# A change to a kernel

A Trainium2 kernel in raw Bass. Each change is traced through the code before it is run; then its result is given, and at the end why.

## The inputs

From the reference program:

~~~python
D_MODEL = 1024
BATCH = 1
SEQ = 256
DEPTH = 2
N_A = DEPTH // 2
N_B = DEPTH - N_A
CONV_W = 3
N_HEADS = 8
HEAD_DIM = D_MODEL // N_HEADS
BLOCK = 256
TOPK = 3
Q_CHUNK = 32
ROT_DIM = HEAD_DIM // 4
ROPE_THETA = 500000.0
MEM_LEN = 256
MEM_HEADS = 4
MEM_HEAD_DIM = D_MODEL // MEM_HEADS
D_FF = ((8 * D_MODEL + 3 * 256 - 1) // (3 * 256)) * 256
EPS = 1e-6
DEPTH_2 = 1
DN_HEADS = 8
DN_HEAD_DIM = 128
DN_WIDTH = DN_HEADS * DN_HEAD_DIM
CONV_K = 5
CHUNK = 64
MLA_HEADS = 8
Q_LORA = 512
KV_LORA = 256
NOPE_DIM = 128
ROPE_DIM = 64
V_DIM = 128
QK_DIM = NOPE_DIM + ROPE_DIM
MLA_WIDTH = MLA_HEADS * V_DIM
ROPE_THETA_2 = 10000.0
Q_BLOCK = 128
N_EXPERTS = 16
CAPACITY_FACTOR = 2
D_EXPERT = 1024
N_BRANCHES = 2
N_MOD = 6
IN_SPLITS = (3 * DN_WIDTH,
             DN_WIDTH,
             2 * DN_HEADS,
             2 * DN_HEADS,
             Q_LORA,
             KV_LORA,
             ROPE_DIM,
             N_BRANCHES * D_MODEL)
N_IN = sum(IN_SPLITS)
def setup_inputs(seed=0):
    out = dict(first_inputs(seed))
    for name, value in second_inputs(seed + 1).items():
        if name != "x":
            out[name + "_2"] = value
    return out
def setup_inputs(seed=0):
    import zlib
    import numpy as np
    out = dict(_drawn_inputs(seed))
    spreads = {}
    factors = {'norm_mem': 8.0,
     'norm_memkv': 8.0,
     'norm_ffn': 3.278,
     'norm_final': 2.714,
     'kv_norm': 8.0,
     'b_mod_2': 4.165,
     'g_mix_2': 5.612,
     'a_log_2': 2.745,
     'dn_o_gain_2': 8.0,
     'q_gain_2': 8.0,
     'w_uq_2': 3.131,
     'kv_gain_2': 8.0,
     'g_ffn_2': 5.005}
    for name, (base, spread) in spreads.items():
        noise = np.random.default_rng([zlib.crc32(name.encode()), seed]).standard_normal(out[name].shape)
        drawn = base * np.exp(spread * noise) if base else spread * noise
        out[name] = __import__('jax').numpy.asarray(drawn.astype(out[name].dtype))
    for name, factor in factors.items():
        out[name] = (out[name] * factor).astype(out[name].dtype)
    return out
~~~

## The kernel

This version passes the check below. Parts that the changes do not touch are left out, as marked.

~~~python
import math
import concourse.bass as bass
import numpy as np
from concourse import mybir
ALU = mybir.AluOpType
ACT = mybir.ActivationFunctionType
F32 = mybir.dt.float32
F32R = mybir.dt.float32r
I32 = mybir.dt.int32
AX_X = mybir.AxisListType.X
P = 128
EPS = 1e-6
RING = 4
LANDED = 2 * 16
AHEAD = 2
CHUNK_W = 2048
BANK = 512
SEQ = 256
D = 1024
KT = D // P
# ... lines 21 to 42 left out
    def do(self, fn, *after):
        self.n += 1
        def run(e):
            for sem, value in after:
                e.wait_ge(sem, value)
            fn(e).then_inc(self.sem, 1)
        self.ops.append(run)
        return (self.sem, self.n)
    def raw(self, fn):
        self.ops.append(fn)
class Chain:
    def __init__(self, e, sem, base):
        self.e, self.sem, self.base, self.k = e, sem, base, 0
    def link(self, ins):
        self.k += 1
        ins.then_inc(self.sem, 1)
        self.e.wait_ge(self.sem, self.base + self.k)
# ... lines 60 to 64 left out
def build(nc, A, out):
    sbuf_at = {}
    top = [0]
    def place(name, shape, dt, offset=None):
        size = 4 * int(np.prod(shape[1:]))
        if offset is None:
            offset = top[0]
            top[0] += (size + 31) // 32 * 32
        sbuf_at[name] = offset
        return nc.alloc_sbuf_tensor_at(name, list(shape), dt, offset=BASE + offset)
    BASE = (nc.sbuf_base + 63) // 64 * 64
    S = {n: nc.alloc_semaphore(n) for n in (
        "pe_done", "act_done", "dve_done", "pool_done", "sp_done",
        "pe_chain", "act_chain", "dve_chain", "pool_chain",
        "hi_ready", "lo_ready", "chunk_used", "act_evac", "dve_evac")}
# ... lines 80 to 86 left out
    G = [sums_at[:, b * BANK:(b + 1) * BANK] for b in range(4)]
    X = [nc.alloc_psum_tensor(f"bank{b}", [P, BANK], F32) for b in range(4)]
    raw = [place(f"w_raw{s}", [P, CHUNK_W], F32) for s in range(RING)]
    whi = [place(f"w_hi{s}", [P, CHUNK_W], F32R) for s in range(RING)]
    wlo = [place(f"w_lo{s}", [P, CHUNK_W], F32R, offset=sbuf_at[f"w_raw{s}"]) for s in range(RING)]
# ... lines 92 to 98 left out
    swap1 = place("swap1", [ROT, ROT], F32)
    rope1 = place("rope1", [ROT, 2, SEQ], F32)
    rope2 = place("rope2", [P, 2, SEQ], F32)
    x = place("x", [P, TT, D], F32)
    h_hi = place("h_hi", [P, KT, SEQ], F32R)
    h_lo = place("h_lo", [P, KT, SEQ], F32R)
# ... lines 105 to 110 stand in the diff
        n = 0
        evac_a = 4
        evac_v = 4
        tiles = None
        bank = 0
    st = Stream()
    def all_used():
        return (S["chunk_used"], RING + st.n)
# ... lines 119 to 123 left out
    def finish(rows_done, rows):
        stored = nc.alloc_semaphore("stored")
        waits = [all_used(), dve_evacs(), act_evacs(), (S["pool_done"], pool.n)]
# ... lines 127 to 152 left out
    def halves(parts):
        if len(parts) == 2:
            return parts
        (dst, src), = parts
# ... lines 157 to 161 left out
    def load_chunks(n, source, base, beside=None):
        def run(e):
            def one(c, u):
# ... lines 165 to 169 left out
                if beside and c in beside:
                    beside[c](e)
            if beside:
# ... lines 173 to 184 left out
    def lo_split(e, m, slot):
# ... lines 186 to 188 left out
        e.tensor_tensor(wlo[slot][:, 0:w], raw[slot][:, 0:w], whi[slot][:, 0:w].bitcast(F32),
                        ALU.subtract).then_inc(S["lo_ready"], 1)
# ... lines 191 to 204 left out
    def first_lo_half(j):
        hs = slice(j * CHUNK_W // 2, (j + 1) * CHUNK_W // 2)
        def run(e):
            e.wait_ge(S["hi_ready"] if j else first_halves_hi, 1)
            ins = e.tensor_tensor(wlo[0][:, hs], raw[0][:, hs], whi[0][:, hs].bitcast(F32), ALU.subtract)
# ... lines 210 to 212 left out
    def gemm(n, source, pe_chunk, act_chunk=None, dve_chunk=None, ready=(), act_ready=(),
             dve_ready=(), follow=AHEAD, act_links=0, dve_links=0, banks_of=None, width=CHUNK_W,
# ... lines 215 to 224 left out
        free = [list(bank_free[(b0 + c) % RING]) for c in range(RING)]
        for c in range(max(0, n - RING), n):
            bank_free[(b0 + c) % RING] = [(evac, e0 + c + 1)]
        def run_pe(e):
            for sem, value in ready:
# ... lines 230 to 252 left out
        def runner(split, chunk, waits, sem, evbase, links, chain):
            def run(e, only=None):
                def one(c, u):
                    splits(e, c, u, split)
                    if chunk is not None:
# ... lines 258 to 261 left out
                        ch = Chain(e, chain[0], chain[1] + c * links)
                        chunk(e, c, (u + b0) % RING, ch).then_inc(sem, 1)
# ... lines 264 to 289 left out
    def chunk_in_parts(source, parts, bk=None, act_chunk=None, dve_chunk=None, act_ready=(), dve_ready=(), dve_links=0, by_dve=False, split_at=0, beside=None, apart=False, late_split=False):
# ... lines 291 to 297 left out
        free = list(bank_free[bk])
# ... lines 299 to 310 left out
        def run_last(e):
            parts[-1](e, bk, slot).then_inc(S["chunk_used"], 1)
# ... lines 313 to 319 left out
        def run_dve(e):
# ... lines 321 to 323 left out
            dve_chunk(e, 0, bk, Chain(e, S["dve_chain"], links)).then_inc(S["dve_evac"], 1)
# ... lines 325 to 347 left out
    def cols(W, width=256, first=0):
        K = W.shape[0]
        v = W.rearrange("(k p) n -> p k n", p=P)
        k = K // P
        def source(c, slot):
            return [(slot[:, 0:k * width].rearrange("p (k n) -> p k n", k=k),
                     v[:, :, bass.ds(c * width + first, width)])]
        return source
    def fm_chunk(bh, bl, width=256, kts=KT):
        fs = width // P
        def chunk(e, c, u, slot):
            by_tile = st.tiles is not None
            for f, k in ([(f, k) for k in range(kts) for f in range(fs)] if by_tile else
# ... lines 361 to 365 left out
                end = k == kts - 1 and (f == fs - 1 or not by_tile)
# ... lines 367 to 372 left out
    def tm_chunk(bh, bl, width=256, kts=KT):
        def chunk(e, c, u, slot):
            for t in range(TT):
                dst = G[u][:, t * width:(t + 1) * width]
                for k in range(kts):
                    if t == 0:
                        wait_tile(e, k)
                    xs = slice(t * P, (t + 1) * P)
                    w0, w1 = whi[slot][:, k * width:(k + 1) * width], wlo[slot][:, k * width:(k + 1) * width]
                    e.matmul(dst, bh[:, k, xs], w0, start=(k == 0), stop=False)
                    e.matmul(dst, bh[:, k, xs], w1, start=False, stop=False)
                    ins = e.matmul(dst, bl[:, k, xs], w0, start=False, stop=(k == kts - 1))
            return ins
        return chunk
# ... lines 387 to 418 left out
    def copy_fm(dst):
        flat = dst.rearrange("p k t -> p (k t)")
        return lambda e, c, u, ch: e.activation(flat[:, bass.ds(c * BANK, BANK)], G[u][:, :], ACT.Copy)
    def copy_tm(dst, width=256, first=0):
        return lambda e, c, u, ch: e.activation(
            dst[:, :, bass.ds(first + c * width, width)],
            G[u][:, 0:TT * width].rearrange("p (t n) -> p t n", t=TT), ACT.Copy)
    def add_tm(dst, width=256):
        def chunk(e, c, u, ch):
            d = dst[:, :, bass.ds(c * width, width)]
            return e.tensor_tensor(d, d, G[u][:, :].rearrange("p (t n) -> p t n", t=TT), ALU.add)
        return chunk
# ... lines 431 to 437 left out
    V1 = r
    vrow = place("vrow", [P, 3, P], F32, offset=F0 + 32832)
    def col(name, k=0):
        return vcol[:, vat[name] + k:vat[name] + k + 1]
    misc = nc.alloc_semaphore("vectors_in")
    mix_in = nc.alloc_semaphore("first_gain_in")
    x_in = nc.alloc_semaphore("x_in")
    pos_in = nc.alloc_semaphore("positions_in")
    ang = place("ang", [P, 4, SEQ], F32, offset=sbuf_at["a_hi"] + 16384)
    pos_f = place("pos_f", [P, 2, SEQ], F32, offset=sbuf_at["a_hi"] + 20480)
    angles = place("angles", [P, 4, SEQ], F32, offset=sbuf_at["a_lo"] + 16384)
    pos_i = place("pos_i", [P, 2, SEQ], I32, offset=sbuf_at["a_lo"] + 20480)
    def load_x(e):
        e.dma_start(x[:, :, :], A["x"][0].rearrange("(t p) d -> p t d", p=P)).then_inc(x_in, 16)
    sp.raw(load_x)
    act.raw(lambda e: e.dma_start(vrow[0:16, 0, :], A["norm_mix"].rearrange("a (k p) -> (a k) p", p=P)).then_inc(mix_in, 16))
    def load_vectors(e):
        for n_, k_ in VROWS[1:]:
# ... lines 456 to 492 left out
    def rstd_rows(src, ready, width, half=None, by_act=False):
# ... lines 494 to 496 left out
        a_ = dve.do(lambda e: e.tensor_tensor_reduce(
            out=xn[:, 0, 0:width], in0=src[:, 0, :], in1=src[:, 0, :], scale=1.0, scalar=0.0,
            op0=ALU.mult, op1=ALU.add, accum_out=ss[:, 0:1]), *ready)
        b_ = act.do(lambda e: e.activation(xn[:, 1, 0:width], src[:, 1, :], ACT.Square,
                                           accum_out=ss[:, 1:2]), *(half or ready))
# ... lines 502 to 512 left out
    def norm_rows(src, ready, half=None, by_act=False):
        rs, t = rstd_rows(src, ready, D, half, by_act)
        t0 = dve.do(lambda e: e.tensor_scalar(xn[:, 0, :], src[:, 0, :], rs[:, 0:1], None, ALU.mult), t)
        t1 = act.do(lambda e: e.activation(xn[:, 1, :], src[:, 1, :], ACT.Copy, scale=rs[:, 1:2]), t)
        return [t0, t1]
    def turn_rows(src, ready, by_pair=None):
        toks = []
        for j in range(KT // 2):
            w = list(ready) + (by_pair[j] if by_pair else []) + [t_id] + ([xfree[j]] if xfree[j] else [])
# ... lines 522 to 530 left out
    def split_features(toks, gain, free, into=None, behind=None, behind_pair=None):
        tls = []
        to_hi, to_lo = into or (h_hi, h_lo)
        for j in range(KT // 2):
            tp = toks[j]
            pair = [(2 * j + kk, X[j][:, kk * SEQ:(kk + 1) * SEQ]) for kk in range(2)]
            for k, xj in pair:
                th = act.do(lambda e, k=k, xj=xj: e.activation(to_hi[:, k, :], xj, ACT.Copy, scale=gain(k)),
                            tp, *free, *([behind[k]] if behind else []))
            for k, xj in pair:
                tl = dve.do(lambda e, k=k, xj=xj: e.scalar_tensor_tensor(
                    out=to_lo[:, k, :], in0=xj, scalar=gain(k), in1=to_hi[:, k, :].bitcast(F32),
                    op0=ALU.mult, op1=ALU.subtract), th)
            xfree[j] = tl
            tls += [tl, tl]
# ... lines 546 to 549 left out
    def split_biased(toks, gain, bias, free, whole):
# ... lines 551 to 555 left out
        def by_act(j):
            for k in (2 * j, 2 * j + 1):
                whole_at[j] = xfree[j] = act.do(lambda e, k=k: e.activation(
                    whole[:, j, k % 2, :], X[j][:, k % 2 * SEQ:(k % 2 + 1) * SEQ], ACT.Identity, bias=bias(k), scale=gain(k)), toks[j])
# ... lines 560 to 569 left out
        for j in range(KT // 2):
            tl = dve.do(lambda e, j=j: e.tensor_tensor(
                h_lo[:, 2 * j:2 * j + 2, :], whole[:, j, :, :], h_hi[:, 2 * j:2 * j + 2, :].bitcast(F32), ALU.subtract), hi_at[j])
            tls += [tl, tl]
        tiles_of[tls[-1]] = tls
        return tls[-1]
    def norm_to_features(src, ready, gain, free, vector=None):
        rows = norm_rows(src, ready)
        if vector is not None:
# ... lines 579 to 585 stand in the diff
        first_q = [0] * 2 if causal is None else [m * P for m in range(2)]
        def scores(h):
            b = h % 2
            w = list(ready(h) if callable(ready) else ready) + ([xfree[b]] if xfree[b] else []) + ([t_soft[h - 2]] if h >= 2 else [])
            tok = None
            for t_ in range(TT):
                tok = pe.do(lambda e, h=h, t_=t_, b=b: score(e, h, t_, X[b][:, t_ * SEQ:t_ * SEQ + keys_of[t_]]), *w)
                w = []
            return tok
        def softmax(h, ts):
# ... lines 596 to 599 left out
            p3 = pbuf[b]
            wfree = [t_pt[h - 2]] if h >= 2 else []
            if causal is not None:
                src = p3[:, :, :]
                tms = [dve.do(lambda e, t_=t_, n=keys_of[t_]: e.tensor_tensor(
                    p3[:, t_, 0:n], s3[:, t_, 0:n], causal[:, t_, 0:n], ALU.add), ts, *wfree, *ready) for t_ in range(TT)]
# ... lines 606 to 611 left out
            t = dve.do(lambda e: e.tensor_scalar(nb, mx, -scale, None, ALU.mult), t)
            for t_ in range(TT):
                te = act.do(lambda e, t_=t_, n=keys_of[t_]: e.activation(
                    p3[:, t_, 0:n], src[:, t_, 0:n], ACT.Exp, bias=nb[:, t_:t_ + 1], scale=scale,
# ... lines 616 to 622 left out
        def turn(h, tp):
            b = h % 2
            w = [tp] + ([xfree[2]] if xfree[2] else []) + [t_id]
            for m in range(2):
                for t_ in range(first_q[m] // P, TT):
                    tok = pe.do(lambda e, m=m, t_=t_, b=b: e.transpose(
                        X[2][:, m * SEQ + t_ * P:m * SEQ + (t_ + 1) * P],
                        pbuf[b][:, t_, m * P:(m + 1) * P], ident[:, :]), *w)
                    w = []
            t_pt[h] = tok
            w = [t_pv[h - 1]] if h >= 1 else []
            if causal is None:
                tc = act.do(lambda e: e.activation(ptbuf[:, :, :], X[2][:, :].rearrange("p (m q) -> p m q", m=2),
                                                   ACT.Copy), tok, *w)
            else:
                flat = ptbuf[:, :, :].rearrange("p m q -> p (m q)")
                for m in range(2):
                    cs = slice(m * SEQ + first_q[m], (m + 1) * SEQ)
                    tc = act.do(lambda e, cs=cs: e.activation(flat[:, cs], X[2][:, cs], ACT.Copy), tok, *w)
            xfree[2] = tc
            return tc
        def values(h, tc):
            in_G = second is not None and h % 2 == 0
            to = G[second] if in_G else X[3]
            w = [tc, *bank_free[second]] if in_G else [tc] + ([xfree[3]] if xfree[3] else [])
            for d in range(kts):
                for m in range(2):
                    f0 = (h * kts + d) * P
                    tok = pe.do(lambda e, d=d, m=m, f0=f0, q=first_q[m]: e.matmul(
                        to[:, d * SEQ + q:(d + 1) * SEQ], v[:, m, f0:f0 + P], ptbuf[:, m, q:SEQ],
                        start=(m == 0), stop=(m == 1)), *w)
# ... lines 654 to 662 stand in the diff
            else:
                xfree[3] = tl
            return tl
        tls = []
        def by_parts():
            tp = {h: softmax(h, scores(h)) for h in range(2)}
            next(parts, None)
            for h in range(heads):
                tc = turn(h, tp[h])
                if h + 2 < heads:
                    tp[h + 2] = softmax(h + 2, scores(h + 2))
                next(parts, None)
                if h == heads - 1:
                    modulate_folded(vector)
                tl = values(h, tc)
                tls.extend([tl] * kts)
            return tl
        def by_heads():
            ts = scores(0)
            tp = softmax(0, ts)
            for h in range(heads):
                if h + 1 < heads:
                    ts = scores(h + 1)
                if h == 0 and "first" in beside:
                    beside["first"]()
                if h in ahead:
                    ahead[h]()
                tc = turn(h, tp)
                if h + 1 < heads:
                    tp = softmax(h + 1, ts)
                if h in beside:
                    beside[h]()
                tl = values(h, tc)
                tls.extend([tl] * kts)
                if h in behind:
                    behind[h]()
            return tl
        tl = by_parts() if parts else by_heads()
        tiles_of[tl] = tls
        xfree[0] = xfree[1] = t_soft[heads - 1]
        return tl
    xn_rope = place("xn_rope", [P, KT, SEQ], F32, offset=sbuf_at["xn"])
# ... lines 705 to 708 left out
    pb0 = place("pb0", [P, TT, SEQ], F32, offset=F0 + 32832)
    pb1 = place("pb1", [P, TT, SEQ], F32, offset=F0 + 34880)
    ptb = place("ptb", [P, 2, SEQ], F32, offset=F0 + 38976)
# ... lines 712 to 716 left out
    causal = place("causal", [P, TT, SEQ], F32, offset=F0 + 36928)
# ... lines 718 to 731 left out
    t_z0 = pool.do(lambda e: e.memset(zT[:, :, 0:CONV1 - 1], 0.0))
# ... lines 733 to 743 left out
        free = list(bank_free[3]) + [t_cw] if j == 0 else []
# ... lines 745 to 778 left out
        free = list(bank_free[3])
# ... lines 780 to 792 left out
    t = pool.do(lambda e: e.memset(causal[:, :, :], 0.0))
    for t_ in range(TT):
        t = pool.do(lambda e, t_=t_: e.affine_select(
            out=causal[:, t_, :], in_=causal[:, t_, :], compare_op=ALU.is_ge, fill=-1e30,
# ... lines 797 to 810 left out
    first_lo_half(0)
    turned = turn_rows(xn, rows)
    unread_identity(3)
    th = split_features(turned, lambda k: col("norm_mix", k), [t_gain], behind_pair={0: lambda: first_lo_half(1)})
    first_split(1)
    t = t_swap
    for j in range(2):
        tp_ = pool.do(lambda e, j=j: e.tensor_copy(pos_f[:, j, :], pos_i[:, j, :]), (pos_in, 48))
        t = pool.do(lambda e, j=j: e.tensor_scalar(ang[:, 0, :], pos_f[:, j, :], invf[:, j:j + 1], None, ALU.mult), tp_, t)
        for q, shift in ((0, 0.25), (1, 0.0)):
            t = pool.do(lambda e, s_=shift: e.tensor_scalar(ang[:, 1, :], ang[:, 0, :], 1.0 / TWO_PI, s_, ALU.mult, ALU.add), t)
            t = pool.do(lambda e: e.tensor_scalar(ang[:, 2, :], ang[:, 1, :], ROUND, None, ALU.add), t)
            t = pool.do(lambda e: e.tensor_scalar(ang[:, 1, :], ang[:, 2, :], -ROUND, None, ALU.add), t)
            for part, (a_, b_) in zip((TP1, TP2, TP3), ((0, 2), (2, 3), (3, 2))):
                t = pool.do(lambda e, p_=part, b_=b_: e.tensor_scalar(ang[:, b_, :], ang[:, 1, :], -p_, None, ALU.mult), t)
                t = pool.do(lambda e, a_=a_, b_=b_: e.tensor_tensor(ang[:, b_, :], ang[:, b_, :], ang[:, a_, :], ALU.add), t)
            t = pool.do(lambda e, s_=shift: e.tensor_scalar(ang[:, 3, :], ang[:, 2, :], s_ * TWO_PI, 3.1415925, ALU.add, ALU.min), t)
            t = pool.do(lambda e, j=j, q=q: e.tensor_scalar(angles[:, 2 * j + q, :], ang[:, 3, :], -3.1415925, None, ALU.max), t)
    t_ang = t
    W = A["conv_w_in"][0]
    def copy_bc(first):
        return lambda e, c, u, ch: e.activation(bc_flat[:, (first + c) * BANK:(first + c + 1) * BANK], G[u][:, :], ACT.Copy)
    gemm(4, cols(W), fm_chunk(h_hi, h_lo), act_chunk=copy_bc(0), ready=[th])
# ... lines 834 to 841 left out
    t_vcol = xfree[0] = dve.do(lambda e: e.tensor_copy(vcol[:, 128:248], V0[:, 128:248]))
    t = act.do(lambda e: e.activation(csil[:, :], vcol[:, vat["c_2"]:vat["c_2"] + KT], ACT.Silu), t_vcol)
    t_cw = dve.do(lambda e: e.tensor_copy(cw[:, :, 32:33], csil[:, :].rearrange("p (k a) -> p k a", a=1)), t, t_cw0)
    mem_rows = norm_rows(mem, [(mem_in, 16), th], by_act=True)
    gemm(4, cols(W, first=D), fm_chunk(h_hi, h_lo), act_chunk=copy_bc(4))
    t_bc = act_evacs()
    def conv_chunk(e, c, u, ch):
        k0 = 2 * c
        z2 = zT[:, k0:k0 + 2, CONV1 - 1:PADZ]
        ch.link(e.tensor_tensor(z2, G[u][:, :].rearrange("p (k t) -> p k t", k=2), cT[:, k0:k0 + 2, :], ALU.mult))
        for w in range(CONV1):
            for k in (k0, k0 + 1):
                y = cT[:, k, :]
                wc = vcol[:, vat["conv_w"] + w * KT + k:vat["conv_w"] + w * KT + k + 1]
                if w == 0:
                    ins = e.tensor_scalar(y, zT[:, k, 0:SEQ], wc, None, ALU.mult)
                else:
                    ins = e.scalar_tensor_tensor(out=y, in0=zT[:, k, w:w + SEQ], scalar=wc, in1=y,
                                                 op0=ALU.mult, op1=ALU.add)
# ... lines 861 to 871 stand in the diff
         dve_ready=[t_bc, t_z0, t_vcol])
    t_conv_out = dve_evacs()
    tiles_of[t_conv_out] = [(S["dve_evac"], ev0 + k // 2 + 1) for k in range(KT)]
    gemm(4, cols(A["mem_w_kv"][0]), fm_chunk(*h2), act_chunk=copy_fm(kT), ready=[t_memkv], act_ready=[t_conv_out],
         beside={j: mod_load(1, j) for j in range(4)})
# ... lines 877 to 883 stand in the diff
        x_ready = dve_evacs()
        rows = norm_rows(x, [x_ready])
        if l == 0:
            gemm(2, cols(W, first=D), tm_chunk(*features), act_chunk=copy_tm(vv), act_ready=[x_ready])
        else:
            gemm(1, cols(W, first=D + 512), tm_chunk(*features), act_chunk=copy_tm(vv, first=512), act_ready=[x_ready],
                 beside={0: mod_load(4, 0)})
        tx = split_features(turn_rows(xn, rows), lambda k: col("norm_mem", 8 * l + k), [all_used()], into=into)
        if l == 0:
            gemm(2, cols(W, first=D + 512), tm_chunk(*features), act_chunk=copy_tm(vv, first=512))
        else:
            gemm(1, cols(W, first=D + 768), tm_chunk(*features), act_chunk=copy_tm(vv, first=768), beside={0: mod_load(4, 1)})
        gemm(3, cols(A["mem_w_q"][l]), fm_chunk(*into), act_chunk=copy_fm(qT), ready=[tx], act_ready=[tx],
             beside={j: mod_load(4, 2 + j) for j in range(2)} if l else None,
# ... lines 898 to 900 left out
        last_queries = chunk_in_parts(cols(A["mem_w_q"][l], first=768), [fm_part(*into, f) for f in range(2)], late_split=True,
                                      act_chunk=lambda e, c, u, ch: e.activation(
                                          qT[:, 6:8, :], G[u][:, :].rearrange("p (k t) -> p k t", k=2), ACT.Copy))
        def score(e, h, t_, dst):
            for k in (2 * h, 2 * h + 1):
                ins = e.matmul(dst, qT[:, k, t_ * P:(t_ + 1) * P], key(k), start=(k == 2 * h), stop=(k == 2 * h + 1))
            return ins
        value_bank = next(b for b in ((st.bank + 3) % RING, (st.bank + 2) % RING) if b != 3)
# ... lines 909 to 915 stand in the diff
        tx = norm_to_features(x, [dve_evacs()], lambda k: col("norm_ffn", 8 * l + k), [all_used()], vector=(2, 5)[l])
        W = A["ffn_w_gu"][l].rearrange("(k p) (h n) -> p k h n", p=P, h=2)
        def source(c, slot):
            dst = slot[:, :].rearrange("p (k h n) -> p k h n", k=KT, h=2)
            return [(dst[:, :, h, :], W[:, :, h, bass.ds(c * P, P)]) for h in range(2)]
        ta = act_evacs()
        def act_silu(e, c, u, ch):
# ... lines 923 to 925 left out
        def dve_gate(e, c, u, ch):
            e.wait_ge(S["act_evac"], ea0 + c + 1)
            pr = prod_g[:, u % 2, :]
            ch.link(e.tensor_tensor(pr, silu_g[:, u % 2, :], G[u][:, SEQ:2 * SEQ], ALU.mult))
            ch.link(e.tensor_copy(a_hi[:, bass.ds(c, 1), :], pr.rearrange("p (a t) -> p a t", a=1)))
            return e.tensor_tensor(a_lo[:, bass.ds(c, 1), :], pr.rearrange("p (a t) -> p a t", a=1),
                                   a_hi[:, bass.ds(c, 1), :].bitcast(F32), ALU.subtract)
        gemm(FT, source, fm_chunk(h_hi, h_lo), act_chunk=act_silu, dve_chunk=dve_gate, dve_links=2,
             ready=[tx], act_ready=[tx], dve_ready=[tx], beside={5: load_late} if l else None)
# ... lines 935 to 940 left out
        for b in DOWN_BANKS:
            t_, hf = b // 2, b % 2
            xs = x[:, t_, hf * BANK:(hf + 1) * BANK]
            tok = dve.do(lambda e, b=b, xs=xs: e.tensor_tensor(xs, xs, G[b][:, :], ALU.add), done[b])
            bank_free[b] = [tok]
            if after_bank:
                after_bank(t_, hf, xs, tok)
            if b == 3:
                half = [tok]
        return tok, half, extra
# ... lines 951 to 953 left out
    def down(n, source, beside, held):
        n0 = down_n["n"]
        down_n["n"] += 4
        free = [list(w) for w in bank_free]
        all_gated = dve_evacs()
        def chunk(e, c, u, slot):
# ... lines 960 to 962 left out
            for kb in ([(kk, b) for b in DOWN_BANKS for kk in range(2)] if last else
# ... lines 964 to 969 left out
                for t_ in (b // 2,):
                    for hf in (b % 2,):
# ... lines 972 to 974 left out
                        xh, xl = a_hi[:, k, t_ * P:(t_ + 1) * P], a_lo[:, k, t_ * P:(t_ + 1) * P]
# ... lines 976 to 981 left out
        gemm_straight(n, source, chunk, beside, held)
        done = {b: (down_bank, 3 * (n0 // 4) + i + 1) for i, b in enumerate(DOWN_BANKS[:3])}
        done[DOWN_BANKS[3]] = all_used()
        return done
    def gemm_straight(n, source, chunk, beside, held=0):
        base = st.n
        load_chunks(n, source, base, beside)
# ... lines 989 to 994 left out
        def ahead(split, n):
# ... lines 996 to 998 left out
        act.raw(ahead(hi_split, n))
        dve.raw(ahead(lo_split, n - held))
        st.n += n
    def rope_fm(buf, tiles, tab, swap, rows, ready, tmp, first=0, between=None):
# ... lines 1003 to 1005 left out
        for j in range(n):
            kk = min(2, tiles - 2 * j)
            b = (first + j) % 4
            w = list(ready) + ([xfree[b]] if xfree[b] else [])
# ... lines 1010 to 1012 left out
            td = dve.do(lambda e, b=b, cs=cs, kk=kk: e.tensor_tensor(
                tf[:, cs].rearrange("p (k t) -> p k t", k=kk),
                X[b][0:rows, 0:kk * SEQ].rearrange("p (k t) -> p k t", k=kk),
                tab[:, 1:2, :].broadcast_to((rows, kk, SEQ)), ALU.mult), tp, t_rope, *ready)
# ... lines 1017 to 1022 left out
    mem_attention(0, h2, (h_hi, h_lo), lambda k: kT[:, k, :], 1)
# ... lines 1024 to 1028 left out
    th = split_features(turned, lambda k: col("kv_norm", k), [all_used()])
    th2 = split_features(turned, lambda k: col("norm_mix", 8 + k), [all_used()], into=h2,
                         behind=tiles_of[th])
    gemm(4, cols(A["w_kv"]), fm_chunk(h_hi, h_lo), act_chunk=copy_fm(kT), ready=[th], act_ready=[th2])
    t_k = act_evacs()
    v_first = chunk_in_parts(cols(A["w_kv"], first=D), [tm_part(h_hi, h_lo, t_) for t_ in range(TT)],
                             act_chunk=lambda e, c, u, ch: copy_tm(vv)(e, 0, u, ch))
# ... lines 1036 to 1040 left out
    gemm(3, cols(A["w_kv"], first=D + 256), tm_chunk(h_hi, h_lo), act_chunk=copy_tm(vv, first=256))
    t_memkv = split_features(turn_rows(xn, rows), lambda k: col("norm_memkv", 8 + k), [all_used()])
    gemm(4, cols(A["moba_w_q"][0]), fm_chunk(*h2), act_chunk=copy_fm(qT), ready=[th2], act_ready=[t_memkv],
         beside={j: mod_load(0, j) for j in range(4)}, folds={c: [(0, c - 1)] for c in (1, 2, 3)})
    t_q = act_evacs()
    def keys2_part(c, bk=None, late_split=False):
        return chunk_in_parts(cols(A["mem_w_kv"][1], first=c * 256), [fm_part(h_hi, h_lo, f) for f in range(2)], bk=bk,
                              late_split=late_split,
                              act_chunk=lambda e, c_, u, ch: e.activation(
                                  keys2[c // 3][:, 2 * c % 6:2 * c % 6 + 2, :], G[u][:, :].rearrange("p (k t) -> p k t", k=2), ACT.Copy))
    def values2_part(c, bk=None):
        return chunk_in_parts(cols(A["mem_w_kv"][1], first=D + c * 256), [tm_part(h_hi, h_lo, t_) for t_ in range(TT)], bk=bk,
                              act_chunk=lambda e, c_, u, ch: copy_tm(vv, first=c * 256)(e, 0, u, ch))
# ... lines 1054 to 1062 left out
        yield from keys2_part(2, bk=1, late_split=True)
        yield from keys2_part(3, bk=2)
        yield from values2_part(0, bk=0)
        yield from values2_part(1, bk=1)
    memory_side = memory_parts()
    def score1(e, h, t_, dst):
# ... lines 1069 to 1075 stand in the diff
    mem_done = [all_used(), dve_evacs(), act_evacs()]
    gt = place("gt", [P, 2, D], F32, offset=F0)
    brow = place("brow", [P, MW], F32, offset=F0 + 24576)
    gate_rows = nc.dram_tensor("gate_rows", [2, D], F32, kind="Internal").ap()
    gfin = place("gfin", [P, D], F32, offset=F0 + 36928)
    mcol = place("mcol", [P, 4, KT], F32, offset=KEEP)
# ... lines 1082 to 1136 left out
    def gained(t_, hf, xs, tok):
        hs = slice(hf * BANK, (hf + 1) * BANK)
        b = 2 * t_ + hf
        bank_free[b] = [act.do(lambda e: e.activation(G[b][:, :], xs, ACT.Square, scale=D ** -0.5, accum_out=sum_at(0, t_, hf)), tok)]
        t_y[t_, hf] = dve.do(lambda e: e.tensor_tensor(xn[:, t_, hs], xs, gfin[:, hs], ALU.mult), tok, (gfin_in, 48))
        if b != DOWN_BANKS[-1]:
            t_sums.append(act.do(lambda e: e.activation(nrow[:, t_, hs], xn[:, t_, hs], ACT.Square, scale=D ** -0.5, accum_out=sum_at(1, t_, hf)),
                                 t_y[t_, hf]))
        else:
            early = dve.do(lambda e: e.scalar_tensor_tensor(
                out=vq[:, 2:4], in0=sums[:, 0:4:2], scalar=EPS, in1=sums[:, 4:8:2], op0=ALU.mult, op1=ALU.add), *t_sums)
            t_sums.append(dve.do(lambda e: e.tensor_tensor_reduce(
                out=nrow[:, t_, hs], in0=xn[:, t_, hs], in1=xn[:, t_, hs], scale=1.0 / D, scalar=0.0,
# ... lines 1150 to 1176 left out
    th = split_biased(turned, lambda k: mcol[:, 1, k:k + 1], lambda k: mcol[:, 0, k:k + 1], [tcol, all_used()], ht4)
# ... lines 1178 to 1184 left out
    vm = place("vm", [P, TT, D], F32, offset=F0 + 24576)
# ... lines 1186 to 1237 left out
    class Conv:
# ... lines 1239 to 1255 left out
        def chunk(self, c, in_parts=False):
# ... lines 1257 to 1287 left out
            if in_parts:
                parts = [fm_part(h_hi, h_lo, f) for f in range(2)]
                if in_parts == "apart" and c < 5:
                    parts[1:] = [fm_part(h_hi, h_lo, 1, ks) for ks in (range(0, 4), range(4, 8))]
                return chunk_in_parts(self.source(c), parts, act_chunk=act_pad,
                                      dve_chunk=dve_conv, dve_links=9, dve_ready=[self.tz], apart=in_parts == "apart")
# ... lines 1294 to 1301 left out
        return chunk_in_parts(cols(Win, first=C_Z + c * 256), [tm_part(h_hi, h_lo, t_, ks_) for t_ in range(TT) for ks_ in np.array_split(range(KT), pieces // 2)],
                              act_chunk=lambda e, c_, u, ch: e.activation(
                                  zs[:, :, c * 256:(c + 1) * 256], G[u][:, :].rearrange("p (t n) -> p t n", t=TT),
                                  ACT.Copy if c < 2 else ACT.Silu),
                              act_ready=[mod_done], bk=bk)
# ... lines 1307 to 1316 left out
    gemm(3, cols(Win, first=C_CQ), fm_chunk(h_hi, h_lo), act_chunk=lat_evac, ready=[th], act_ready=[th, t_x0])
# ... lines 1318 to 1331 left out
    gemm(1, kr_source, kr_chunk, act_chunk=kr_evac, width=KT * 96)
    t_krab = act_evacs()
    sums_done = {}
    for j, (k0, k1) in enumerate(((0, 4), (4, 6))):
# ... lines 1336 to 1348 left out
    for j, (k0, k1) in enumerate(((0, 4), (4, 6))):
# ... lines 1350 to 1412 left out
    gemm(4, uq_source, uq_chunk, act_chunk=uq_evac, ready=[t_lq], act_ready=[t_l], width=4 * 384,
         beside={c: uq_rotated(c) for c in range(4)})
# ... lines 1415 to 1444 left out
    t_kz = pool.do(lambda e: e.memset(krz[0][64:128, :], 0.0), t_l)
    t_kz = pool.do(lambda e: e.memset(krz[1][0:64, :], 0.0), t_kz)
# ... lines 1447 to 1451 left out
        dve.do(lambda e, b=b, cs=cs: e.tensor_tensor(krz[b][cs, :], krr[cs, :], krt[cs, :], ALU.add), t, t_l)
    t_q = rope_fm(qr, 4, rope2, swap2, P, [t_uq, t_swap2], xn_rope)
    t_rope2 = t_q
# ... lines 1455 to 1459 left out
    t_ukv = act_evacs()
# ... lines 1461 to 1473 left out
        pool.do(lambda e, b=b, cs=cs: e.memset(blk[cs, cs], 1.0), t)
        pool.do(lambda e, b=b, cs=cs: e.memset(hal[cs, b, :], 1.0), t)
        t2 = pool.do(lambda e, b=b, cs=cs: e.memset(tri[cs, :, cs], 1.0), t)
        pool.do(lambda e, cs=cs: e.affine_select(out=id64[cs, :], in_=id64[cs, :], compare_op=ALU.not_equal,
                                                 fill=1.0, base=0, pattern=[[-1, CH]], channel_multiplier=1), t2)
        pool.do(lambda e, cs=cs: e.affine_select(out=tri[cs, 0, cs], in_=tri[cs, 0, cs], compare_op=ALU.is_ge,
                                                 fill=0.0, base=0, pattern=[[1, CH]], channel_multiplier=-1), t2)
        pool.do(lambda e, cs=cs: e.affine_select(out=tri[cs, 1, cs], in_=tri[cs, 1, cs], compare_op=ALU.is_ge,
                                                 fill=0.0, base=0, pattern=[[-1, CH]], channel_multiplier=1), t2)
# ... lines 1483 to 1565 left out
    class Group:
# ... lines 1567 to 1687 left out
        def inverse(self, bk, bfree, turn_bank, hooks, scaled_free, *free):
# ... lines 1689 to 1700 left out
            def small_mm(out_bank, lhs, rhs, *w):
                for s_ in range(NS):
                    for b in range(2):
                        cs = slice(64 * b, 64 * b + 64)
                        tok = pe.do(lambda e, cs=cs, s_=s_: e.matmul(out_bank[cs, s_ * 64:s_ * 64 + 64], lhs[cs, s_, :],
# ... lines 1706 to 1731 left out
            def scaled_keys(turned, t_):
                from_, store, b, tp = turned[t_]
                for d_ in range(2):
                    for h in range(4):
                        s_ = d_ * 8 + self.h0 + h
                        tok = act.do(lambda e, d_=d_, h=h, s_=s_: e.activation(
# ... lines 1738 to 1741 left out
            def scaled_keys_dve(turned, t_):
                from_, store, b, tp = turned[t_]
                for d_ in range(2):
                    gv = streams(ek, self.h0)[:, t_, d_, :].rearrange("p (h a) -> p h a", a=1).broadcast_to((P, 4, P))
                    tok = dve.do(lambda e, d_=d_, gv=gv: e.tensor_tensor(
# ... lines 1747 to 1750 left out
            def scaled_values(turned, t_):
                from_, store, b, tp = turned[t_]
                for c in (2 * t_, 2 * t_ + 1):
                    cs = slice(64 * (c % 2), 64 * (c % 2) + 64)
                    for d_ in range(2):
                        step = 3 - c if d_ else c
                        gv = streams(beta, self.h0)[cs, t_, d_, :].rearrange("p (h a) -> p h a", a=1).broadcast_to((64, 4, P))
                        tok = dve.do(lambda e, cs=cs, step=step, gv=gv: e.tensor_tensor(
# ... lines 1759 to 1884 left out
    def sig_tm(dst, func, first=0):
        return lambda e, c, u, ch: e.activation(
            dst[:, :, first + c * 256:first + (c + 1) * 256], G[u][:, :].rearrange("p (t n) -> p t n", t=TT), func)
    first_gat = chunk_in_parts(cols(Win, first=C_G + D), [tm_part(h_hi, h_lo, t_) for t_ in range(TT)],
# ... lines 1889 to 1894 left out
    unit_side = group[0].unit(lambda: [(st.bank + j) % RING for j in range(4)], t_rope2, split_squares=True)
# ... lines 1896 to 1912 left out
            next(unit_side)
            next(unit_side)
            next(gates_side)
            next(gates_side)
        elif h == 7:
            next(unit_side)
# ... lines 1919 to 1925 stand in the diff
    gat_ready.append(to)
    conv[0].last_silu()
    def gate_chunk(dst, col0, func, c, *free):
        gemm(1, cols(Win, first=col0 + c * 256), tm_chunk(h_hi, h_lo), act_chunk=sig_tm(dst, func, c * 256), act_ready=list(free))
    def weave(*parts):
        parts = [iter(p_) for p_ in parts]
        while parts:
            for p_ in list(parts):
                if next(p_, parts) is parts:
                    parts.remove(p_)
    def mla_out(c):
        def chunk(e, c_, u, ch):
            cs = slice(c * 256, (c + 1) * 256)
            return e.tensor_tensor(merged[:, :, cs], G[u][:, :].rearrange("p (t n) -> p t n", t=TT), gat[:, :, cs], ALU.mult)
        gemm(1, cols(A["w_o_mla_2"][0], first=c * 256), tm_chunk(a_hi, a_lo), dve_chunk=chunk,
             ready=[to] if c == 0 else [], dve_ready=[t_gat, to])
    def first_masks():
        yield from group[0].decays(X, xl, to)
        group[0].exponents(to)
        yield
        yield from group[0].masks(X, xl, to)
    xl = {b: [xfree[b]] for b in range(4)}
    first_side = first_masks()
    conv[1] = Conv(1, to, conv[0].silu[5])
    for c in range(4):
        if c:
            gate_chunk(gat, C_G + D, ACT.Sigmoid, c, to)
# ... lines 1953 to 1971 left out
    t_mla = [all_used(), dve_evacs(), act_evacs()]
# ... lines 1973 to 1991 left out
    t_multiplied = [all_used()]
# ... lines 1993 to 1999 left out
        free = [group[0].t_T, group[0].t_vb, *group[0].t_ks]
# ... lines 2001 to 2023 left out
        return chunk_in_parts(cols(Win, first=C_G + c * 256), [tm_pairs(h_hi, h_lo, pairs[a_:b_]) for a_, b_ in ((0, 5), (5, 10), (10, 16))],
                              split_at=1 if c < 3 else None, act_chunk=lambda e, c_, u, ch: sig_tm(ga, ACT.Sigmoid, c * 256)(e, 0, u, ch), act_ready=group[0].done)
# ... lines 2026 to 2046 left out
    class OutNorm:
# ... lines 2048 to 2086 left out
        def features(self, j, bk, *free):
# ... lines 2088 to 2092 left out
            k0 = self.h0 + 2 * j
# ... lines 2094 to 2097 left out
            th = act.do(lambda e: e.activation(hi, x3, ACT.Copy, scale=gain), tp)
            tl = dve.do(lambda e: e.scalar_tensor_tensor(out=lo, in0=x3, scalar=gain, in1=hi.bitcast(F32),
# ... lines 2100 to 2180 left out
    def merged_features(c, t_in):
# ... lines 2182 to 2184 left out
        th = act.do(lambda e: e.activation(h_hi[:, dsl, :], x3, ACT.Copy), tp)
        tl = dve.do(lambda e: e.tensor_tensor(h_lo[:, dsl, :], x3, h_hi[:, dsl, :].bitcast(F32), ALU.subtract), th)
# ... lines 2187 to 2210 left out
    for c in range(1, 4):
        half = chunk_in_parts(cols(A["w_o_dn_2"][0], first=c * 256),
                              [lambda e, u, slot, c=c, t=t: dn_chunk(c, (t,))(e, 0, u, slot) for t in range(TT)],
                              dve_chunk=merge(c), dve_links=1, by_dve=True, split_at=0 if c < 3 else None)
# ... lines 2215 to 2345 left out
    def residual_in(*chunks):
        for c in chunks:
            tok = pe.do(lambda e, c=c: e.matmul(G[c][:, :].rearrange("p (t n) -> p t n", t=TT), ident[:, :],
                                                x[:, :, c * 256:(c + 1) * 256], start=True, stop=False), t_x1)
        return tok
    def router_part(c):
        for t_ in range(TT):
            for k in (2 * c, 2 * c + 1):
                tok = pe.do(lambda e, t_=t_, k=k: e.matmul(
# ... lines 2355 to 2370 left out
    first_out = chunk_in_parts(cols(A["w_out_2"][0]), [out_part(range(0, 4)), out_part(range(4, 6)), out_part(range(6, 8))],
                               dve_chunk=residual(0), dve_links=1, by_dve=True, split_at=None, beside=next_experts(0))
# ... lines 2373 to 2505 left out
        dve.do(lambda e, c=c: e.tensor_copy(gtq[32 * c:32 * c + 32, :], gt[32 * c:32 * c + 32, 1, c * 256:(c + 1) * 256]), tp)
# ... lines 2507 to 2679 left out
    arrays, A = {}, {}
# ... lines 2681 to 2683 left out
        A[name] = nc.dram_tensor(f"in_{name}_dram", a.shape, mybir.dt.from_np(a.dtype), kind="ExternalInput").ap()
# ... lines 2685 to 2688 left out
~~~

## The check

Each version is built for the chip and then run in the instruction-level simulator with its race detector on. The run must end, and the outputs must be finite and agree with the reference within bounds. A version can fail by a data race, a semaphore race, a deadlock, NaN or inf, wrong values, a read of memory that it has not written, or a refusal by the build. The simulator fills memory that was never written with NaN and refuses most reads of bytes that still belong to an earlier tile.

## Change 1, to the kernel above

~~~diff
--- before.py
+++ after.py
@@ -105,6 +105,9 @@
     xn = place("xn", [P, TT, D], F32)
     a_hi = place("a_hi", [P, FT, SEQ], F32R)
     a_lo = place("a_lo", [P, FT, SEQ], F32R)
+    o_hi = place("o_hi", [P, KT, SEQ], F32R, offset=sbuf_at["a_hi"] + 128)
+    o_lo = place("o_lo", [P, KT, SEQ], F32R, offset=sbuf_at["a_lo"] - 128)
+    m_hi = place("m_hi", [P, KT, SEQ], F32R, offset=sbuf_at["a_hi"] + 8 * SEQ * 4 + 256)
     invf = place("invf", [P, 2], F32)
     F0 = top[0]
     class Stream:
@@ -579,7 +582,8 @@
             for j in range(4):
                 modulate(vector, j)
         return split_features(turn_rows(xn, rows), gain, free)
-    def attention(heads, kts, scale, score, v, pbuf, ptbuf, ready, vector=None, causal=None, free=(), parts=None, second=None, beside=None, behind=None, ahead=None):
+    def attention(heads, kts, scale, score, v, pbuf, ptbuf, ready, vector=None, causal=None, free=(), parts=None, second=None, beside=None, behind=None, ahead=None, out=(o_hi, o_lo)):
+        out_hi, out_lo = out
         t_soft, t_pt, t_pv = {}, {}, {}
         sc0 = 64
         keys_of = [SEQ] * TT if causal is None else [(t_ + 1) * P for t_ in range(TT)]
@@ -654,9 +658,9 @@
                     w = []
             t_pv[h] = tok
             o3 = to[:, 0:kts * SEQ].rearrange("p (d q) -> p d q", d=kts)
-            th = act.do(lambda e: e.activation(a_hi[:, h * kts:(h + 1) * kts, :], o3, ACT.Copy), tok, *free)
-            tl = dve.do(lambda e: e.tensor_tensor(a_lo[:, h * kts:(h + 1) * kts, :], o3,
-                                                  a_hi[:, h * kts:(h + 1) * kts, :].bitcast(F32),
+            th = act.do(lambda e: e.activation(out_hi[:, h * kts:(h + 1) * kts, :], o3, ACT.Copy), tok, *free)
+            tl = dve.do(lambda e: e.tensor_tensor(out_lo[:, h * kts:(h + 1) * kts, :], o3,
+                                                  out_hi[:, h * kts:(h + 1) * kts, :].bitcast(F32),
                                                   ALU.subtract), th, *free)
             if in_G:
                 bank_free[second] = [tl]
@@ -861,11 +865,11 @@
                 ch.link_but_one(ins, last=(w, k) == (CONV1 - 1, k0 + 1))
         y2 = cT[:, k0:k0 + 2, :]
         ch.link(e.tensor_tensor(y2, y2, bT[:, k0:k0 + 2, :], ALU.mult))
-        ch.link(e.tensor_copy(a_hi[:, k0:k0 + 2, :], y2))
-        return e.tensor_tensor(a_lo[:, k0:k0 + 2, :], y2, a_hi[:, k0:k0 + 2, :].bitcast(F32), ALU.subtract)
-    h2 = (a_hi[:, 8:16, :], a_lo[:, 8:16, :])
+        ch.link(e.tensor_copy(o_hi[:, k0:k0 + 2, :], y2))
+        return e.tensor_tensor(o_lo[:, k0:k0 + 2, :], y2, o_hi[:, k0:k0 + 2, :].bitcast(F32), ALU.subtract)
+    h2 = (m_hi, a_lo[:, 8:16, :])
     keys2 = [place("keys2a", [P, 6, SEQ], F32, offset=sbuf_at["a_lo"] + 16 * SEQ * 4),
-             place("keys2b", [P, 2, SEQ], F32, offset=sbuf_at["a_hi"] + 16 * SEQ * 4)]
+             place("keys2b", [P, 2, SEQ], F32, offset=sbuf_at["m_hi"] + 8 * SEQ * 4)]
     t_memkv = split_features(turn_rows(xn, mem_rows), lambda k: col("norm_memkv", k), [t_vcol], into=h2)
     ev0 = st.evac_v
     gemm(4, cols(W, first=2 * D), fm_chunk(h_hi, h_lo), dve_chunk=conv_chunk, dve_links=9,
@@ -877,7 +881,7 @@
     for j, (tab, n_) in enumerate(((rope1, ROT), (rope2, P))):
         for q in range(2):
             t_rope = act.do(lambda e, j=j, q=q, tab=tab, n_=n_: e.activation(tab[:, q, :], angles[0:n_, 2 * j + q, :], ACT.Sin), t_ang)
-    gemm(4, cols(A["conv_w_out"][0]), tm_chunk(a_hi, a_lo), dve_chunk=add_tm(x), ready=[t_conv_out],
+    gemm(4, cols(A["conv_w_out"][0]), tm_chunk(o_hi, o_lo), dve_chunk=add_tm(x), ready=[t_conv_out],
          folds={c: [(1, c)] for c in range(4)})
     def mem_attention(l, features, into, key, vector):
         W = A["mem_w_kv"][l]
@@ -909,7 +913,7 @@
         to = attention(4, 2, 256 ** -0.5, score, vv, (pb0, pb1), ptb,
                        lambda h: [values_ready, (S["act_evac"], q_evacs - 2 + h)], free=[all_used()],
                        vector=vector, parts=last_queries, second=value_bank)
-        gemm(4, cols(A["mem_w_o"][l]), tm_chunk(a_hi, a_lo), dve_chunk=add_tm(x), ready=[to])
+        gemm(4, cols(A["mem_w_o"][l]), tm_chunk(o_hi, o_lo), dve_chunk=add_tm(x), ready=[to])
         for j in range(4):
             sp.raw(mod_load((2, 5)[l], j))
     def ffn(l, between=None, after_bank=None):
@@ -1069,7 +1073,7 @@
         return e.matmul(dst, qT[:, h, t_ * P:(t_ + 1) * P], kT[:, h, 0:(t_ + 1) * P], start=True, stop=True)
     to = attention(8, 1, 128 ** -0.5, score1, vv, (pb0, pb1), ptb, [t_q, t1, t_causal],
                    causal=causal, free=[all_used()], vector=0, parts=memory_side, second=3)
-    gemm(4, cols(A["moba_w_o"][0]), tm_chunk(a_hi, a_lo), dve_chunk=add_tm(x), ready=[to])
+    gemm(4, cols(A["moba_w_o"][0]), tm_chunk(o_hi, o_lo), dve_chunk=add_tm(x), ready=[to])
     mem_attention(1, (h_hi, h_lo), h2, lambda k: keys2[k // 6][:, k % 6, :], 4)
     A0 = sbuf_at["a_hi"]
     XN = sbuf_at["xn"]
@@ -1919,7 +1923,7 @@
     def score2(e, h, t_, dst):
         e.matmul(dst, qn[:, h, t_ * P:(t_ + 1) * P], kn[:, h, :], start=True, stop=False)
         return e.matmul(dst, qr[:, h // 2, t_ * P:(t_ + 1) * P], krz[h % 2][:, :], start=False, stop=True)
-    to = attention(8, 1, 192 ** -0.5, score2, vm, (pb0, pb1), ptb, [t_ukv, t_rope2, t_kz], free=[all_used()],
+    to = attention(8, 1, 192 ** -0.5, score2, vm, (pb0, pb1), ptb, [t_ukv, t_rope2, t_kz], free=[all_used()], out=(a_hi, a_lo),
                    beside={"first": z_second, **{h: lambda h=h: beside_head(h) for h in range(1, 8)}},
                    behind={h: lambda h=h: behind_head(h) for h in (2, 4, 7)},
                    ahead={h: lambda h=h: ahead_of_head(h) for h in (2, 4)})
~~~

### Trace

**Step 1. The hunks.**
- Hunk 1 places `o_hi` at `a_hi`+128, `o_lo` at `a_lo`-128 and `m_hi` at `a_hi`+8448, each `[P, 8, 256]` F32R over existing bytes. `top` does not grow.
- Hunks 2 and 3 give `attention` an `out` pair, by default `(o_hi, o_lo)`. Its ACT and DVE evacuations write that pair.
- Hunk 4 makes `conv_chunk` write `o_hi`/`o_lo`, makes `h2 = (m_hi, a_lo[:, 8:16, :])`, and puts `keys2b` at `m_hi`+8192.
- Hunks 5, 6 and 7 make the `conv_w_out`, `mem_w_o` and `moba_w_o` gemms read `o_hi`/`o_lo`.
- Hunk 8 passes `out=(a_hi, a_lo)` to the third attention.
- No semaphore, count, bank or wait changes.

**Step 2. Byte map per partition.**
D_FF = (8959 // 768) * 256 = 2816. `FT` is defined in a left-out line; with the feed-forward width in tiles it is 22. That fits `keys2a`, which ends at tile 16 + 6 = 22. Each of `a_hi` and `a_lo` is then 22 * 1024 = 22528 bytes. Let H be the offset of `a_hi`; `a_lo` follows at H+22528 = L.
- `o_hi`: H+128 to H+8320.
- `m_hi`: H+8448 to H+16640.
- `keys2b`: H+16640 to H+18688.
- `o_lo`: L-128 to L+8064, that is H+22400 up to L, then on into `a_lo`.
- `h2[1]`: L+8192 to L+16384.
- `keys2a`: L+16384 to L+22528.

These six do not overlap each other. The offsets are multiples of 4, and dtype and partition start are unchanged, so element alignment holds.

**Step 3. What else lives in those bytes?**
- `ang = place("ang", [P, 4, SEQ], F32, offset=sbuf_at["a_hi"] + 16384)` covers H+16384 to H+20480.
- `pos_f` at `a_hi`+20480 covers H+20480 to H+22528.
- `angles` covers L+16384 to L+20480.
- `pos_i` covers L+20480 to L+22528.

Before the change, `h2[0]` was `a_hi[:, 8:16, :]`, H+8192 to H+16384, ending exactly where `ang` begins. Now `m_hi` runs 256 bytes further: `m_hi[:, 7, 192:256]` is the same storage as `ang[:, 0, 0:64]`. Likewise the first 128 bytes of `o_lo`, `o_lo[:, 0, 0:32]`, are `pos_f[:, 1, 224:256]`. `angles` and `pos_i` are not touched by the new tensors.

**Step 4. Is the write of `m_hi` tile 7 ordered with Pool's use of `ang`?**
Pool writes row 0 by `e.tensor_scalar(ang[:, 0, :], pos_f[:, j, :], invf[:, j:j + 1], ...)` for j = 0 and 1. It reads row 0 in `e.tensor_scalar(ang[:, 1, :], ang[:, 0, :], 1.0 / TWO_PI, ...)` for each q. The part pairs (0, 2), (2, 3), (3, 2) use row 0 too: the first add reads it, and the second pass over q needs it intact. Each j runs 1 copy, 1 multiply and two passes of 11 instructions, 24 in all, 48 for both. Only the end of this chain is `t_ang`. The chain starts on `(pos_in, 48)` and `t_swap`.

The other side is `t_memkv = split_features(turn_rows(xn, mem_rows), ..., [t_vcol], into=h2)`. For j = 0 it writes tiles 0 and 1; for j = 1, tiles 2 and 3; for j = 3, tiles 6 and 7. Each ACT write waits on `tp, *free`, with `free = [t_vcol]`, and `tp` is the PE transpose. Tile 7 spans H+15616 to H+16640.

**Step 5. Could a transitive wait supply the order?**
`mem_rows` waits on `(mem_in, 16)` and `th`. `th` comes from the first `split_features`, whose `free` is `[t_gain]`, issued before the angle loop. `turn_rows` adds `t_id` and `xfree`. `t_vcol` is a DVE copy out of `V0`; its printed call names no wait, and lines 834 to 841 that lead to it are left out. The two gemms in between wait on `th`, chunk counts and evacuations. None of these printed tokens is `t_ang`.

ACT's own order gives nothing either: its printed wait on `t_ang` is in the `rope1`/`rope2` `ACT.Sin` instructions, issued after `t_memkv` and after the `mem_w_kv` gemm. The Trainium skill's overview states that engines run independently and synchronize only through semaphores. No printed edge joins the ACT write to the Pool chain, so it is two unordered accesses with at least one write.

**Step 6. Does `conv_chunk` meet the same on `pos_f`?**
For c = 0, k0 = 0, and DVE writes `o_lo[:, 0:2, :]`, including H+22400 to H+22528. Pool writes `pos_f[:, 1, :]` with the j = 1 `tensor_copy`, then reads it in the j = 1 multiply. `dve_ready=[t_bc, t_z0, t_vcol]`: `t_bc` is an ACT evacuation count, and `t_z0` is a Pool memset issued before the angle loop, so its value does not cover the loop. For c = 1 to 3 the `o_lo` tiles lie beyond the overlap. Only the first trip collides, and again no printed wait closes it. The earlier code wrote `a_lo[:, 0:2, :]` from L, which `pos_f` never reached.

**Step 7. Are all readers moved with their writers?**
`conv_w_out` reads `o_hi`/`o_lo` after `t_conv_out`, written for k = 0 to 7 by four chunks. `mem_w_o` and `moba_w_o` follow attentions with the default `out`: 4 heads * 2 or 8 heads * 1 fill eight tiles. `mla_out` reads `a_hi`/`a_lo`, which the third attention writes through its explicit `out`. No stale name appears.

**Step 8. Later reuse.**
`keys2_part(3)` writes `keys2b` (2 * 3 % 6 = 0, tiles 0 and 1) during the MoBA attention. Its bytes touch neither `m_hi` nor `o_lo`, and `ang` is dead after the rope tables. Attention writes to `o_lo` carry `free=[all_used()]`, so PE reads of FFN tile 21 through the `a_hi` name are finished. `dve_gate` waits on `tx`, whose split waits for `all_used()`, covering the `mem_w_o` reads. These hold.

**Step 9. Weighing.**
The shifted windows break two boundaries: 256 bytes of `ang` under `m_hi` tile 7, and 128 bytes of `pos_f` under `o_lo` tile 0. The first is met earlier in program order. Corrupted angles would depend on timing, whereas the missing order holds on every schedule, so the race ranks above wrong values. The remaining doubt is a wait in left-out lines 834 to 841. The forecast is that the race detector will report Pool's accesses to `ang` or `pos_f` against ACT's write of `m_hi` or DVE's write of `o_lo`.

Verdict before the run: it fails with a data race (chance of passing: 6 in 100).

### Result

The version failed with a data race.

~~~text
RaceCondition: Single-core race (core 0)
WRITE(m_hi_82) without proper synchronization with prior op READ(ang_85) which is Pool instruction #63, but this WRITE is only synchronized with Pool instructions through #21.
Prior Instruction I-17900 :  PL TensorTensor wait:S[pool_done]>=57 out=[dt.float32@ang_85_set+512:[[1024, 128], [1, 256]]] in=[dt.float32@ang_85_set+512:[[1024, 128], [1, 256]], dt.float32@ang_85_set:[[1024, 128], [1, 256]]] op=AluOpType.add  update:S[pool_done]++1
Current Instruction I-12556 : ACT Activation wait:S[dve_done]>=15 out=[dt.float32r@m_hi_82_set+1792:[[2048, 128], [1, 256]]] in=[dt.float32@bank3_set+256:[[512, 128], [1, 256]], 0, dt.float32@vcol_67_set+39:[[256, 128], [1, 1]], 0] func=ActivationFunctionType.Copy  update:S[act_done]++1
~~~

## Trying a fix

Steps 4 and 5 found this: the ACT write of `m_hi` at +1792, tile 7, is synchronized with Pool only through #21, while #63 still reads `ang` row 0. Step 6 names the same slip at `o_lo` and `pos_f`. Both writers need `t_ang`, which keeps the new windows.

~~~diff
--- before.py
+++ after.py
@@ -871,8 +871,8 @@
     keys2 = [place("keys2a", [P, 6, SEQ], F32, offset=sbuf_at["a_lo"] + 16 * SEQ * 4),
              place("keys2b", [P, 2, SEQ], F32, offset=sbuf_at["m_hi"] + 8 * SEQ * 4)]
-    t_memkv = split_features(turn_rows(xn, mem_rows), lambda k: col("norm_memkv", k), [t_vcol], into=h2)
+    t_memkv = split_features(turn_rows(xn, mem_rows), lambda k: col("norm_memkv", k), [t_vcol, t_ang], into=h2)
     ev0 = st.evac_v
     gemm(4, cols(W, first=2 * D), fm_chunk(h_hi, h_lo), dve_chunk=conv_chunk, dve_links=9,
-         dve_ready=[t_bc, t_z0, t_vcol])
+         dve_ready=[t_bc, t_z0, t_vcol, t_ang])
     t_conv_out = dve_evacs()
     tiles_of[t_conv_out] = [(S["dve_evac"], ev0 + k // 2 + 1) for k in range(KT)]
~~~

`t_ang` ends the chained Pool work, so every access to `ang` and `pos_f` precedes ACT's writes of `m_hi` and DVE's writes of `o_lo`. No count or space changes. Pool's printed angle chain waits only on `pos_in` and `t_swap`, likely both early, so a cycle is unlikely. The main risk is a left-out tensor that the shifted windows also cross, hidden until now by the first race. Chance of passing: 82 in 100.

The patched version passed the check.

The run confirms that the two added waits suffice, though the patched version was not run on a chip. The patch cures the fault but orders more than needed: all eight `m_hi` tiles wait, though only tile 7 meets `ang`, and both edges wait for the whole angle chain. Row 0 is last read 6 Pool instructions before its end, `pos_f` 22 before. The `dve_ready` hunk was not tested alone. The try's sentence that both writers need `t_ang` asks for one wait too many. In `split_features` each DVE instruction waits for the ACT write before it, which now waits for `t_ang`, and `conv_chunk` is issued later on the same DVE queue. By the printed code the first added wait therefore orders the `o_lo` writes too, and the one in `dve_ready` adds no order (not run).

## Why change 1 failed

The deciding rule, that engines synchronize only through semaphores, is in the Trainium skill's overview. In the passing kernel no semaphore ordered the memory features against the angle work: `a_hi[:, 8:16, :]` ended at byte 16384, where `ang` begins, so disjoint bytes were the protection. A chip could be harmed too: depending on timing, the rotary angles or the memory features would be overwritten (not run).

The trace in hindsight. Steps 3 to 5 decided it, and they hold. The open doubt about left-out lines 834 to 841 is settled: whatever they hold, synchronization reaches only Pool #21. Step 2's 22 tiles rested on a left-out `FT`.

Step 6's second fault, 128 bytes of `pos_f` under `o_lo` tile 0, is not named by the message, and that race was not run alone. The patched version keeps both overlaps and orders each with `t_ang`.

To carry over. When a buffer placed inside a shared region is shifted or enlarged, compute its start and end in bytes against every other tensor placed there. For each overlap that two engines use, at least one of them to write, find the semaphore waits, direct or through other engines, that order the two uses.
